# A change to a kernel

A Trainium2 kernel in raw Bass. Each change is traced through the code before it is run; then its result is given, and at the end why.

## The inputs

From the reference program:

~~~python
D_MODEL = 1024
BATCH = 1
SEQ = 1024
DEPTH = 2
CHUNK = 64
N_MIXERS = 2
EPS = 1e-6
SGU_BLOCK = 128
GMLP_HIDDEN = 2 * D_MODEL
SGU_GROUPS = 8
SGU_GROUP_DIM = GMLP_HIDDEN // SGU_GROUPS
N_HEADS = 16
HEAD_DIM = D_MODEL // N_HEADS
LEFT_CHUNKS = 8
BAND = (LEFT_CHUNKS + 1) * CHUNK
REL_MIN = -(CHUNK - 1)
REL_MAX = 128
N_REL = REL_MAX - REL_MIN + 1
D_FF = -(-(8 * D_MODEL) // (3 * 256)) * 256
N_A = (DEPTH + 1) // 2
N_B = DEPTH // 2
kernel_name = "hybrid_gmlp_chunkattn_trunk"
_drawn_inputs = setup_inputs
def setup_inputs(seed: int = 0) -> dict:
    key = jax.random.key(seed)
    ks = jax.random.split(key, 16)
    f32 = jnp.float32
    def nrm(k, shape, scale):
        return jax.random.normal(k, shape, f32) * scale
    return {
        "x": jax.random.normal(ks[0], (BATCH, SEQ, D_MODEL), f32),
        "norm_mix_g": 1.0 + nrm(ks[1], (DEPTH, D_MODEL), 0.05),
        "norm_ffn_g": 1.0 + nrm(ks[2], (DEPTH, D_MODEL), 0.05),
        "final_g": 1.0 + nrm(ks[3], (D_MODEL,), 0.05),
        "a_w_in": nrm(ks[4], (N_A, D_MODEL, 2 * GMLP_HIDDEN), D_MODEL ** -0.5),
        "a_v_gain": 1.0 + nrm(ks[5], (N_A, GMLP_HIDDEN), 0.05),
        "a_w_s": nrm(ks[6], (N_A, SGU_GROUPS, SGU_BLOCK, SGU_BLOCK), 0.5 * SGU_BLOCK ** -0.5),
        "a_b_s": 1.0 + nrm(ks[7], (N_A, SGU_GROUPS, SGU_BLOCK), 0.1),
        "a_w_out": nrm(ks[8], (N_A, GMLP_HIDDEN, D_MODEL), GMLP_HIDDEN ** -0.5),
        "b_w_qkv": nrm(ks[9], (N_B, D_MODEL, 3 * N_HEADS * HEAD_DIM), D_MODEL ** -0.5),
        "b_rel_bias": nrm(ks[10], (N_B, N_HEADS, N_REL), 0.5),
        "b_w_out": nrm(ks[11], (N_B, N_HEADS * HEAD_DIM, D_MODEL), (N_HEADS * HEAD_DIM) ** -0.5),
        "ffn_w_gate": nrm(ks[12], (DEPTH, D_MODEL, D_FF), D_MODEL ** -0.5),
        "ffn_w_up": nrm(ks[13], (DEPTH, D_MODEL, D_FF), D_MODEL ** -0.5),
        "ffn_w_down": nrm(ks[14], (DEPTH, D_FF, D_MODEL), D_FF ** -0.5),
    }
def setup_inputs(seed=0):
    import zlib
    import numpy as np
    out = dict(_drawn_inputs(seed))
    spreads = {}
    factors = {'a_v_gain': 4.039}
    for name, (base, spread) in spreads.items():
        noise = np.random.default_rng([zlib.crc32(name.encode()), seed]).standard_normal(out[name].shape)
        drawn = base * np.exp(spread * noise) if base else spread * noise
        out[name] = __import__('jax').numpy.asarray(drawn.astype(out[name].dtype))
    for name, factor in factors.items():
        out[name] = (out[name] * factor).astype(out[name].dtype)
    return out
~~~

## The kernel

This version passes the check below. Parts that the changes do not touch are left out, as marked.

~~~python
from contextlib import ExitStack
import concourse.bass as bass
from concourse import mybir
F32 = mybir.dt.float32
F32R = mybir.dt.float32r
ALU = mybir.AluOpType
ACT = mybir.ActivationFunctionType
P = 128
SEQ = 1024
D = 1024
KT = D // P
HALF = SEQ // 2
NH2 = SEQ // HALF
UNIT = 1024
CHUNK = 64
EPS = 1e-6
GMLP = 2 * D
GROUPS = 8
GDIM = GMLP // GROUPS
BLOCKS = SEQ // P
CB = GMLP // 512
HEADS = 16
HD = D // HEADS
PAIRS = HEADS // 2
LEFT = 8 * CHUNK // P
WIN = (LEFT + 1) * P
N_REL = 192
REV = WIN + P - 1
MASKED = -1e30
D_FF = 2816
CHUNKS = D_FF // (2 * P)
RAW = 2
RING = 6
U_V = CB * 4
U_G = GROUPS * 4
U_F = CHUNKS * 6
U_B = PAIRS * 4
B_V, B_G = 0, U_V
B_F1 = B_G + U_G
B_B = B_F1 + U_F
B_F2 = B_B + U_B
UNITS = B_F2 + U_F
def ge(eng, sem, value):
    if isinstance(value, int) and value <= 0:
        return
    eng.wait_ge(sem, value)
def repeat(eng, n, body):
    body(0, True, False)
    with eng.Fori(1, n - 1) as it:
        body(it, False, False)
    body(n - 1, False, True)
def trunk(nc, x_t, gains, v_gain, w_s_t, b_s, rel_rev, ident_d, w_units, out_t):
    v_scratch = nc.dram_tensor("v_scratch", [BLOCKS, P, GMLP], F32).ap()
    rel_scratch_t = nc.dram_tensor("rel_scratch", [HEADS, REV], F32)
    rel_scratch = rel_scratch_t.ap()
    with ExitStack() as ctx:
        def sb(name, shape, dt=F32, at=ctx):
            return at.enter_context(nc.sbuf_tensor(name, shape, dt))
        def sem(name):
            return ctx.enter_context(nc.semaphore(name))
        bank = [ctx.enter_context(nc.psum_tensor(f"bank{i}", [P, 512], F32)) for i in range(4)]
        scores = ctx.enter_context(nc.psum_tensor("scores", [P, 1024], F32))
        probs_t = ctx.enter_context(nc.psum_tensor("probs_t", [P, 1024], F32))
# ... lines 64 to 82 left out
        rowmax = sb("rowmax", [P, 2])
        negmax = sb("negmax", [P, 2])
# ... lines 85 to 102 left out
        q_hi = sb("q_hi", [P, SEQ], F32R)
        q_lo = sb("q_lo", [P, SEQ], F32R)
        k_hi = sb("k_hi", [P, SEQ], F32R)
        k_lo = sb("k_lo", [P, SEQ], F32R)
        vz_hi = sb("vz_hi", [P, BLOCKS, 2, P], F32R)
        vz_lo = sb("vz_lo", [P, BLOCKS, 2, P], F32R)
        bias = sb("bias", [P, 2, WIN])
        prob = [sb(f"prob{i}", [P, WIN]) for i in range(2)]
# ... lines 111 to 116 left out
        taken, step_begun = sem("taken"), sem("step_begun")
        small_in = sem("small_in")
        rel_in, rel_padded, rel_out = sem("rel_in"), sem("rel_padded"), sem("rel_out")
        x_in = [sem(f"x_in{h}") for h in range(NH2)]
        consts = sem("consts")
        raw_in = [sem(f"raw_in{i}") for i in range(RAW)]
        w_split = sem("w_split")
        v_used = sem("v_used")
        sq_done, acc_done, mean_done = sem("sq_done"), sem("acc_done"), sem("mean_done")
        std_done, rstd_done = sem("std_done"), sem("rstd_done")
        hn_full, hn_hi_done, hn_done = sem("hn_full"), sem("hn_hi_done"), sem("hn_done")
# ... lines 128 to 144 left out
        p_done, p_read = sem("p_done"), sem("p_read")
        p_hi = sem("p_hi")
        qk_done, biased, neg_done, exp_done = sem("qk_done"), sem("biased"), sem("neg_done"), sem("exp_done")
        inv_done, normed, t_done = sem("inv_done"), sem("normed"), sem("t_done")
        pt_hi_done, pt_lo_done, pv_done = sem("pt_hi_done"), sem("pt_lo_done"), sem("pv_done")
        o_hi_done, o_lo_done = sem("o_hi_done"), sem("o_lo_done")
        bias_in, bias_masked, vz_zero = sem("bias_in"), sem("bias_masked"), sem("vz_zero")
        y_full = sem("y_full")
        y_out = [sem(f"y_out{i}") for i in range(2)]
        def r32(ap):
            return ap.bitcast(F32)
        def toks(h):
            return slice(h * HALF, (h + 1) * HALF)
        NORMS = ["load", "G", "F1", "B", "F2"]
        EARLY = [5, 5, 5, KT, 5]
        def x_final(eng, n, h, k):
            before = NORMS[n]
            if before == "load":
                eng.wait_ge(x_in[h], 16)
            elif before == "B":
                eng.wait_ge(p_read, p_number(PAIRS - 1, f"out{h}", k, True) + 1)
            else:
                its = GROUPS if before == "G" else CHUNKS
                eng.wait_ge(hid[before].added, 16 * (its - 1) + 8 * h + k + 1)
        def mean_bank(n, h):
            return bank[4 + h] if NORMS[n] in ("load", "B") else bank[4 * h]
        P_BODY = 24
        def p_number(it, what, i=0, last=False):
            if isinstance(it, int) and it < 0:
                return i
            at = {"k": 0, "v": 2, "vt": 4, "out0": 6, "q": 14, "out1": 14 if last else 16}[what] + i
            return it * P_BODY + (2 + at)
        def flipped(ap):
            return ap.rearrange("p (t c) -> p t c", c=P)[:, :, ::-1]
        def tiled(ap):
            return ap.rearrange("p (t c) -> p t c", c=P)
        def p_bank(it, what, i=0, last=False):
            return bank[p_number(min(it, 0) if isinstance(it, int) else 0, what, i, last) % 3]
        def in_heads(vz, h, view=lambda ap: ap):
            return view(vz[:, 4 * h:4 * h + 4, :, :]).rearrange("p t a (b c) -> p t (a b) c", c=HD)[:, :, 0::3, :]
        def by_head(ap):
            return ap[:, :].rearrange("p (t a c) -> p t a c", t=4, a=2)
        block = ctx.enter_context(nc.Block())
        @block.sync
        def _(sp):
            def unit(u, r, split):
                ge(sp, w_split, split)
                src = w_units[u] if isinstance(u, int) else w_units[bass.ds(u, 1), :, :].rearrange("u p n -> (u p) n")
                sp.dma_start(raw[r][:, :], src).then_inc(raw_in[r], 16)
            sp.dma_start(gain[:, :, :], gains).then_inc(small_in, 16)
            sp.dma_start(vgain[:, :], v_gain).then_inc(small_in, 16)
            sp.dma_start(ident[:, :], ident_d).then_inc(small_in, 16)
            sp.dma_start(rel, rel_rev).then_inc(rel_in, 16)
            for h in range(NH2):
                sp.dma_start(x[:, :, toks(h)], x_t[:, :, toks(h)].rearrange("k p n -> p k n")).then_inc(x_in[h], 16)
            for r in range(RAW):
                unit(r, r, 0)
            sp.wait_ge(rel_padded, 3)
            sp.dma_start(rel_scratch, rel_pad).then_inc(rel_out, 16)
            with sp.Fori(1, UNITS // RAW) as j:
                for r in range(RAW):
                    unit(j * RAW + r, r, j * (2 * RAW) + (2 * r - 2 * RAW + 2))
            for h in range(NH2):
                for k in range(KT):
                    sp.wait_ge(y_full, h * KT + k + 1)
                    sp.dma_start(out_t[k][:, toks(h)], full[k % 2][:, :]).then_inc(y_out[k % 2], 16)
            for i in range(2):
                sp.wait_ge(y_out[i], 16 * KT)
        @block.gpsimd
        def _(pool):
            def split(u, r, loads, slot):
                pool.wait_ge(raw_in[r], loads)
                pool.sem_inc(taken)
                pool.tensor_scalar(w_hi[slot][:, :], raw[r][:, :], 1.0, 1.0, ALU.mult, ALU.mult).then_inc(w_split, 1)
                pool.wait_ge(w_split, u * 2 + 1)
                pool.tensor_tensor(w_lo[slot][:, :], raw[r][:, :], r32(w_hi[slot][:, :]),
                                   ALU.subtract).then_inc(w_split, 1)
            def units(base, count, per, used):
                def one(it):
                    for s in range(per):
                        used(it, s)
                        split(it * per + (base + s), (base + s) % RAW,
                              it * (16 * per // RAW) + 16 * ((base + s) // RAW + 1), s)
                one(0)
                with pool.Fori(1, count) as it:
                    one(it)
            def used_v(it, s):
                if s < 3:
# ... lines 233 to 235 left out
            def used_g(it, s):
                if isinstance(it, int):
                    pool.wait_ge(v_done, CB * BLOCKS)
                elif s < 2:
                    pool.wait_ge(hid["G"].mm, it * 4 + (s - 1))
                else:
                    pool.wait_ge(hid["G"].down, it * 16)
            def used_f(name):
                def used(it, s):
                    if not isinstance(it, int):
                        if s < 4:
                            pool.wait_ge(hid[name].mm, it * 4 + (s // 2 - 1))
                        else:
                            pool.wait_ge(hid[name].down, it * 16)
                    elif name == "F1":
                        if s < 2:
                            pool.wait_ge(hid["G"].mm, 4 * GROUPS - 1 + s)
                        else:
                            pool.wait_ge(hid["G"].down, 16 * GROUPS)
                    else:
                        pool.wait_ge(p_done, [p_number(PAIRS - 2, "out1", 7), p_number(PAIRS - 1, "k", 1),
                                              p_number(PAIRS - 1, "v", 1)][s] + 1 if s < 3
                                     else p_number(PAIRS - 1, "out1", 7, True) + 1)
                return used
            def used_b(it, s):
                if isinstance(it, int):
                    pool.wait_ge(hid["F1"].mm, 4 * CHUNKS - 1 + s // 2)
                elif s == 0:
                    pool.wait_ge(p_done, it * P_BODY + (2 - 2 * P_BODY + 24))
                else:
                    before = {1: ("k", 1), 2: ("v", 1), 3: ("q", 1)}[s]
                    pool.wait_ge(p_done, it * P_BODY + (p_number(0, *before) + 1 - P_BODY))
            units(B_V, CB, 4, used_v)
            units(B_G, GROUPS, 4, used_g)
            units(B_F1, CHUNKS, 6, used_f("F1"))
            units(B_B, PAIRS, 4, used_b)
            units(B_F2, CHUNKS, 6, used_f("F2"))
        @block.tensor
        def _(pe):
            def product(out, lhs, rhs, start, stop, signal=None):
                (lh, ll), (rh, rl) = lhs, rhs
                pe.matmul(out, lh, rh, start=start, stop=False)
                pe.matmul(out, lh, rl, start=False, stop=False)
                last = pe.matmul(out, ll, rh, start=False, stop=stop)
                if signal is not None:
                    last.then_inc(signal, 1)
            def w(slot, lo, hi):
                return w_hi[slot][:, lo:hi], w_lo[slot][:, lo:hi]
            def hn(k, sl):
                return hn_hi[:, k, sl], hn_lo[:, k, sl]
            def project(out, slot, unit, h, norm, signal=None):
                pe.wait_ge(w_split, unit * 2 + 2)
                for k in range(KT):
                    pe.wait_ge(hn_done, 16 * norm + 8 * h + k + 1)
                    product(out, w(slot, k * P, (k + 1) * P), hn(k, toks(h)), k == 0, k == KT - 1,
                            signal if k == KT - 1 else None)
            def mean(n, h):
                pe.wait_ge(acc_done, 7 * (NH2 * n + h) + 7)
                pe.matmul(mean_bank(n, h)[:, :], ones[:, :], acc[:, :], start=True, stop=True).then_inc(mean_done, 1)
            def v_block(it, first, last):
                for th in range(NH2):
                    for j in range(4):
                        pe.wait_ge(w_split, it * 8 + (2 * j + 2))
                        for kk in range(2):
                            k = 2 * j + kk
                            pe.wait_ge(hn_done, 8 * th + k + 1)
                            for t in range(4 * th, 4 * th + 4):
                                if k == 0:
                                    ge(pe, v_gelu, it * 8 + (t - 7))
                                end = t == 4 * th + 3 and kk == 1 and th == 1 and j < 3
                                product(bank[t][:, :], hn(k, slice(t * P, (t + 1) * P)), w(j, kk * 512, kk * 512 + 512),
                                        k == 0, k == KT - 1, v_done if k == KT - 1 else v_used if end else None)
            def hidden(name, u0, per, it, first, last, norm, event, hi, lo):
                s = hid[name]
                for j in range(4):
                    h, f = divmod(j, 2)
                    ge(pe, s.full, it * 4 + (j - 1))
                    event(it, h, f, s)
                    if first and j == 0:
                        mean(norm, 1)
                for h in range(NH2):
                    pe.wait_ge(v_gelu, CB * BLOCKS)
                    pe.wait_ge(s.lo, it * 4 + (2 * h + 2))
                    for n in range(KT):
                        d = 8 * h + n
                        ge(pe, s.added, it * 16 + (d - 3))
                        for f in range(2):
                            slot = per - 2 + f
                            if h == 0 and n == 0:
                                pe.wait_ge(w_split, (it * per + (u0 + slot)) * 2 + 2)
                            product(bank[4 + d % 4][:, :], w(slot, n * P, (n + 1) * P),
                                    (hi[:, f, toks(h)], lo[:, f, toks(h)]), f == 0, f == 1, s.down if f == 1 else None)
                        if last and h == 1 and n == 2:
                            mean(norm + 1, 0)
            def gmlp_event(it, h, f, s):
# ... lines 331 to 335 left out
                for t in range(4):
                    product(bank[2 * f][:, t * P:(t + 1) * P], (v_hi[:, t, ch], v_lo[:, t, ch]),
                            (ws_hi[:, :], ws_lo[:, :]), True, True, s.mm if t == 3 else None)
            def ffn_event(u0, norm):
                def event(it, h, f, s):
                    project(bank[2 * f][:, :], 2 * f, it * 6 + (u0 + 2 * f), h, norm)
                    project(bank[2 * f + 1][:, :], 2 * f + 1, it * 6 + (u0 + 2 * f + 1), h, norm, s.mm)
                return event
            def fill(it, what, i=0, last=False):
                ge(pe, p_read, p_number(it, what, i, last) - 2)
                return p_bank(it, what, i, last)
            def query_product(it, h, unit, slot):
                ge(pe, p_read, p_number(it, "q", h) - 2)
                project(p_bank(it, "q", h)[:, :], slot, unit, h, 2, p_done)
            def out_product(it, h, n, last, slot):
                out = fill(it, f"out{h}", n, last)
                product(out[:, :], w(slot, n * P, (n + 1) * P), (o_hi[:, :], o_lo[:, :]), True, True, p_done)
            def scores_of(it, s):
                i, head = divmod(s, 2)
                rows = slice(head * HD, (head + 1) * HD)
                if s == 0:
                    pe.wait_ge(p_read, p_number(it, "k", 1) + 1)
                ge(pe, biased, it * 16 + s)
                off = max(0, LEFT - i) * P
                tq = slice(i * P, (i + 1) * P)
                parts = ([(off, LEFT * P)] if off < LEFT * P else []) + [(LEFT * P, WIN)]
                for at, to in parts:
                    tk = slice((i - LEFT) * P + at, (i - LEFT) * P + to)
                    product(scores[:, at:to], (q_hi[rows, tq], q_lo[rows, tq]), (k_hi[rows, tk], k_lo[rows, tk]),
                            True, True, qk_done if to == WIN else None)
            def transpose_probs(it, s):
                i = s // 2
                pe.wait_ge(normed, it * 16 + (s + 1))
                ge(pe, pt_lo_done, it * 16 + s)
                for j in range(max(0, LEFT - i), LEFT + 1):
                    t = pe.transpose(probs_t[:, j * P:(j + 1) * P], prob[s % 2][:, j * P:(j + 1) * P], ident[:, :])
                t.then_inc(t_done, 1)
            def values(it, s):
                i, head = divmod(s, 2)
                pe.wait_ge(p_read, p_number(it, "vt", i // 4) + 1)
                pe.wait_ge(pt_lo_done, it * 16 + (s + 1))
                if s % 8 == 0:
# ... lines 378 to 385 left out
            def attention(it, first, last):
                u = it * 4 + B_B
                if first:
                    query_product(-1, 0, B_B, 0)
                    mean(2, 1)
                    query_product(-1, 1, B_B, 0)
                for h in range(NH2):
                    project(fill(it, "k", h)[:, :], 1, u + 1, h, 2, p_done)
                for m in range(19):
                    if m < 16:
                        scores_of(it, m)
                    if m < 2:
                        project(fill(it, "v", m)[:, :], 2, u + 2, m, 2, p_done)
                    if m == 2:
                        for h in range(NH2):
                            pe.wait_ge(p_read, p_number(it, "v", h) + 1)
                            out = fill(it, "vt", h)
                            for t in range(4):
                                tr = pe.transpose(out[:, t * P:(t + 1) * P], atmp[h][:, t * P:(t + 1) * P], ident[:, :])
                            tr.then_inc(p_done, 1)
                    if 0 <= m - 2 < 16:
                        transpose_probs(it, m - 2)
                    if 0 <= m - 3 < 16:
                        values(it, m - 3)
                    if m >= 11:
                        if m == 11:
                            pe.wait_ge(w_split, (u + (3 if last else 4)) * 2 + 2)
                            pe.wait_ge(o_lo_done, it * 2 + 1)
                        out_product(it, 0, m - 11, last, 3 if last else 0)
                if not last:
                    for h in range(NH2):
                        query_product(it, h, u + 3, 3)
                pe.wait_ge(o_lo_done, it * 2 + 2)
                for n in range(KT):
                    out_product(it, 1, n, last, 3 if last else 0)
                    if last and n == 2:
                        mean(3, 0)
            pe.wait_ge(small_in, 48)
            pe.wait_ge(consts, 1)
            mean(0, 0)
            mean(0, 1)
            repeat(pe, CB, v_block)
            def gmlp(it, first, last):
                hidden("G", B_G, 4, it, False, last, 0, gmlp_event, y_hi, y_lo)
            repeat(pe, GROUPS, gmlp)
            def ffn1(it, first, last):
                hidden("F1", B_F1, 6, it, first, last, 1, ffn_event(B_F1, 1), h_hi, h_lo)
            repeat(pe, CHUNKS, ffn1)
            repeat(pe, PAIRS, attention)
            pe.wait_ge(p_read, p_number(PAIRS - 1, "out1", 7, True) + 1)
            def ffn2(it, first, last):
                hidden("F2", B_F2, 6, it, first, last, 3, ffn_event(B_F2, 3), h_hi, h_lo)
            repeat(pe, CHUNKS, ffn2)
            mean(4, 1)
        @block.scalar
        def _(act):
# ... lines 442 to 454 left out
            def norm(n, h0_squares=True):
                for k in range(KT if h0_squares else 0):
                    square(n, 0, k)
                for k in range(EARLY[n]):
                    square(n, 1, k)
                std(n, 0)
                hi(n, 0)
                for k in range(EARLY[n], KT):
                    square(n, 1, k)
                std(n, 1)
                hi(n, 1)
# ... lines 466 to 523 left out
                def one(it, first, last):
                    s = hid[name]
                    for j in range(4):
                        f = j % 2
                        act.wait_ge(s.mm, it * 4 + (j + 1))
                        act.activation(atmp[f][:, :], bank[2 * f][:, :], ACT.Silu).then_inc(s.act, 1)
                        hi_of_event(s, it, j, h_hi)
                    if last:
                        norm(n)
                return one
            def load_bias(pair):
                act.dma_start(bias[:, :, :], bass.AP(rel_scratch_t, pair * (2 * REV), [[1, P], [REV, 2], [1, WIN]])
                              ).then_inc(bias_in, 16)
            def p_hi_part(it, what, i, dst, src=None, scale=1.0):
                act.wait_ge(p_done, p_number(it, what, i) + 1)
                act.activation(dst, src if src is not None else p_bank(it, what, i)[:, :], ACT.Copy,
                               scale=scale).then_inc(p_hi, 1)
            def attention(it, first, last):
                if first:
                    load_bias(0)
                    for h in range(NH2):
                        p_hi_part(-1, "q", h, flipped(q_hi[:, toks(h)]), tiled(p_bank(-1, "q", h)[:, :]), HD ** -0.5)
                for h in range(NH2):
                    p_hi_part(it, "k", h, k_hi[:, toks(h)])
                for m in range(19):
                    if m == 2:
                        for h in range(NH2):
                            p_hi_part(it, "vt", h, in_heads(vz_hi, h), by_head(p_bank(it, "vt", h)))
                    if 0 <= m - 2 < 16:
                        s = m - 2
                        off = max(0, LEFT - s // 2) * P
                        act.wait_ge(t_done, it * 16 + (s + 1))
                        ge(act, pv_done, it * 16 + (s - 1))
                        act.activation(pt_hi[s % 2][:, off:], probs_t[:, off:WIN], ACT.Copy).then_inc(pt_hi_done, 1)
                    if m < 16:
                        off = max(0, LEFT - m // 2) * P
                        act.wait_ge(neg_done, it * 16 + (m + 1))
                        act.activation(prob[m % 2][:, off:], prob[m % 2][:, off:], ACT.Exp,
                                       bias=negmax[:, m % 2:m % 2 + 1],
                                       accum_out=rowsum[:, m % 2:m % 2 + 1]).then_inc(exp_done, 1)
                    if m == 15 and not last:
                        load_bias(it + 1)
                    if m in (10, 18):
                        act.wait_ge(pv_done, it * 16 + (8 if m == 10 else 16))
                        if m == 18:
                            act.wait_ge(p_done, p_number(it, "out0", 7) + 1)
                        act.activation(flipped(o_hi[:, :]), tiled(bank[3][:, :]), ACT.Copy).then_inc(o_hi_done, 1)
                if not last:
                    for h in range(NH2):
                        p_hi_part(it, "q", h, flipped(q_hi[:, toks(h)]), tiled(p_bank(it, "q", h)[:, :]), HD ** -0.5)
                else:
                    norm(3)
            act.wait_ge(consts, 1)
            norm(0)
            act.wait_ge(hn_done, 16)
            repeat(act, CB, v_block)
            act.wait_ge(v_sum, CB)
            act.activation(rv[:, :], ssq[:, :], ACT.Sqrt, bias=eps[:, 0:1], scale=1.0 / GMLP).then_inc(rv_std, 1)
            for r in range(4):
                act.wait_ge(v_out[r], 2 * CB * 16)
# ... lines 584 to 593 left out
        def _(dve):
            def add_squares(n, h, k):
                base = 7 * (NH2 * n + h)
                dve.wait_ge(sq_done, 8 * (NH2 * n + h) + k + 1)
                ge(dve, acc_done, base + k - 1)
                dve.tensor_tensor(acc[:, :], acc[:, :], atmp[k % 2][:, :], ALU.add).then_inc(acc_done, 1)
            def inverse(n, h):
                dve.wait_ge(std_done, NH2 * n + h + 1)
                dve.reciprocal(rstd[h][:, :], rstd[h][:, :]).then_inc(rstd_done, 1)
                dve.wait_ge(rstd_done, NH2 * n + h + 1)
# ... lines 604 to 617 left out
            def norm(n, add=lambda h, k: None, h0_added=False):
                for k in range(KT):
                    if not h0_added:
                        add(0, k)
                    if k:
                        add_squares(n, 0, k)
                for k in range(EARLY[n]):
                    add(1, k)
                    if k:
                        add_squares(n, 1, k)
                inverse(n, 0)
                for k in range(KT):
                    normed_tile(n, 0, k)
                for k in range(EARLY[n], KT):
                    add(1, k)
                    add_squares(n, 1, k)
                inverse(n, 1)
                for k in range(KT):
                    normed_tile(n, 1, k)
            vst = [atmp[0], atmp[1], full[0], full[1]]
            def v_block(it, first, last):
                for t in range(BLOCKS):
                    dve.wait_ge(v_gelu, it * 8 + (t + 1))
                    ge(dve, v_ssq, it * 8 + t)
                    if t == 0:
                        ge(dve, v_sum, it * 1)
                    dve.tensor_tensor_reduce(mixed[:, :], vst[t % 4][:, :], vst[t % 4][:, :], 1.0, 0.0, ALU.mult,
                                             ALU.add, ssq_part[:, t:t + 1]).then_inc(v_ssq, 1)
                dve.wait_ge(v_ssq, it * 8 + 8)
                dve.tensor_tensor(ssq[:, :], ssq[:, :], ssq_part[:, :], ALU.add).then_inc(v_sum, 1)
# ... lines 648 to 692 left out
                def one(it, first, last):
                    s = hid[name]
                    for j in range(4):
                        f = j % 2
                        dve.wait_ge(s.act, it * 4 + (j + 1))
                        split_product(s, it, j, h_lo, h_hi, atmp[f][:, :], bank[2 * f + 1][:, :])
                    all_adds(s, it, last, n)
                return one
            def p_lo_part(it, what, i, number, dst, hi_part, src=None):
                src = src if src is not None else p_bank(it, what, i)[:, :]
                dve.wait_ge(p_hi, it * 6 + (2 + number))
                dve.tensor_tensor(dst, src, hi_part, ALU.subtract).then_inc(p_read, 1)
            def query_lo(it, h):
                dve.wait_ge(p_hi, it * 6 + (2 + 5 + h))
                dve.scalar_tensor_tensor(flipped(q_lo[:, toks(h)]), tiled(p_bank(it, "q", h)[:, :]), HD ** -0.5,
                                         flipped(r32(q_hi[:, toks(h)])), ALU.mult, ALU.subtract).then_inc(p_read, 1)
            def mask_bias(it):
                dve.wait_ge(bias_in, (it + 1) * 16)
                dve.memset(bias[CHUNK:P, :, WIN - CHUNK:WIN], MASKED).then_inc(bias_masked, 1)
                dve.memset(bias[0:CHUNK, :, 0:CHUNK], MASKED).then_inc(bias_masked, 1)
            def attention(it, first, last):
                def out_add(h, n):
                    dve.wait_ge(p_done, p_number(it, f"out{h}", n, last) + 1)
                    dve.tensor_tensor(x[:, n, toks(h)], p_bank(it, f"out{h}", n, last)[:, :], x[:, n, toks(h)],
                                      ALU.add).then_inc(p_read, 1)
                if first:
                    for part in (vz_hi, vz_lo):
                        for head in range(2):
                            dve.memset(r32(part[:, :, head, (1 - head) * HD:(2 - head) * HD]), 0.0).then_inc(vz_zero, 1)
                    for h in range(NH2):
                        query_lo(-1, h)
                    mask_bias(0)
                for h in range(NH2):
                    p_lo_part(it, "k", h, 1 + h, k_lo[:, toks(h)], r32(k_hi[:, toks(h)]))
                for m in range(19):
                    if m < 16:
                        off = max(0, LEFT - m // 2) * P
                        c = slice(m % 2, m % 2 + 1)
                        dve.wait_ge(qk_done, it * 16 + (m + 1))
                        if m == 0:
                            dve.wait_ge(bias_masked, it * 2 + 2)
                        ge(dve, t_done, it * 16 + (m - 1))
                        dve.sem_inc(step_begun)
                        dve.tensor_tensor_reduce(prob[m % 2][:, off:], scores[:, off:WIN], bias[:, m % 2, off:],
                                                 1.0, -3.0e38, ALU.add, ALU.max, rowmax[:, c]).then_inc(biased, 1)
                        dve.wait_ge(biased, it * 16 + (m + 1))
                        dve.tensor_scalar(negmax[:, c], rowmax[:, c], -1.0, None, ALU.mult).then_inc(neg_done, 1)
                    if 0 <= m - 1 < 16:
                        s = m - 1
                        off = max(0, LEFT - s // 2) * P
# ... lines 743 to 745 left out
                        dve.wait_ge(inv_done, it * 16 + (s + 1))
                        dve.tensor_scalar(prob[s % 2][:, off:], prob[s % 2][:, off:], rowinv[:, c], None,
                                          ALU.mult).then_inc(normed, 1)
                    if m < 2:
                        dve.wait_ge(p_done, p_number(it, "v", m) + 1)
                        dve.tensor_copy(atmp[m][:, :], p_bank(it, "v", m)[:, :]).then_inc(p_read, 1)
                    if m == 2:
                        for h in range(NH2):
# ... lines 754 to 758 left out
                        dve.wait_ge(pt_hi_done, it * 16 + (s + 1))
                        dve.tensor_tensor(pt_lo[s % 2][:, off:], probs_t[:, off:WIN], r32(pt_hi[s % 2][:, off:]),
                                          ALU.subtract).then_inc(pt_lo_done, 1)
                    if m in (10, 18):
                        dve.wait_ge(o_hi_done, it * 2 + (1 if m == 10 else 2))
                        dve.tensor_tensor(flipped(o_lo[:, :]), tiled(bank[3][:, :]), flipped(r32(o_hi[:, :])),
                                          ALU.subtract).then_inc(o_lo_done, 1)
                    if m >= 11:
                        out_add(0, m - 11)
                if not last:
                    for h in range(NH2):
                        query_lo(it, h)
                    for n in range(KT):
                        out_add(1, n)
                    mask_bias(it + 1)
                else:
                    norm(3, out_add, h0_added=True)
            dve.memset(ones[:, :], 1.0 / D)
            dve.memset(eps[:, :], EPS)
            dve.memset(ssq[:, :], 0.0)
# ... lines 779 to 795 left out
def kernel(x, norm_mix_g, norm_ffn_g, final_g, a_w_in, a_v_gain, a_w_s, a_b_s, a_w_out, b_w_qkv, b_rel_bias,
# ... lines 797 to 807 left out
    units = np.empty((UNITS, P, UNIT), np.float32)
    at = 0
    def put(unit):
        nonlocal at
        units[at] = unit
# ... lines 813 to 827 left out
    for pair in range(PAIRS):
# ... lines 829 to 846 left out
    ins = [nc.dram_tensor(name + "_in", t.shape, F32, kind="ExternalInput").ap() for name, t in arrays.items()]
    out = nc.dram_tensor("out_t", (KT, P, SEQ), F32, kind="ExternalOutput").ap()
# ... lines 849 to 852 left out
~~~

## The check

Each version is built for the chip and then run in the instruction-level simulator with its race detector on. The run must end, and the outputs must be finite and agree with the reference within bounds. A version can fail by a data race, a semaphore race, a deadlock, NaN or inf, wrong values, a read of memory that it has not written, or a refusal by the build. The simulator fills memory that was never written with NaN and refuses most reads of bytes that still belong to an earlier tile. The race detector takes semaphore waits and drains, with what follows from them, as order. Queue order serves between TensorE's matmuls and transposes, except in the row-tile case below; on another engine it does not order a compute instruction's write after an earlier compute instruction's read, whatever the distance. It also counts as data races, when nothing orders them, two engines on one PSUM bank and 32-partition quadrant, reads included; two matmuls from different row tiles of one tiling mode into one bank and quadrant; and two Pool instructions in which different Q7 cores both read or both write the same 16 partitions, the cores being counted from each operand's start partition. A wait on an engine's compute instruction covers its earlier compute instructions. Most reads of SBUF or PSUM bytes last written under another tensor's name are refused, padding included.

## Change 1, to the kernel above

~~~diff
--- before.py
+++ after.py
@@ -25,6 +25,8 @@
 LEFT = 8 * CHUNK // P
 WIN = (LEFT + 1) * P
 N_REL = 192
+SHIFT = P
+SPLIT = 512 - SHIFT
 REV = WIN + P - 1
 MASKED = -1e30
 D_FF = 2816
@@ -117,7 +119,7 @@
         taken, step_begun = sem("taken"), sem("step_begun")
         small_in = sem("small_in")
         rel_in, rel_padded, rel_out = sem("rel_in"), sem("rel_padded"), sem("rel_out")
-        x_in = [sem(f"x_in{h}") for h in range(NH2)]
+        x_in = [[sem(f"x_in{h}_{k}") for k in range(KT)] for h in range(NH2)]
         consts = sem("consts")
         raw_in = [sem(f"raw_in{i}") for i in range(RAW)]
         w_split = sem("w_split")
@@ -156,30 +158,48 @@
         def toks(h):
             return slice(h * HALF, (h + 1) * HALF)
         NORMS = ["load", "G", "F1", "B", "F2"]
-        EARLY = [5, 5, 5, KT, 5]
+        EARLY = [0, 5, 5, KT, 5]
         def x_final(eng, n, h, k):
             before = NORMS[n]
             if before == "load":
-                eng.wait_ge(x_in[h], 16)
+                eng.wait_ge(x_in[h][k], 16)
             elif before == "B":
-                eng.wait_ge(p_read, p_number(PAIRS - 1, f"out{h}", k, True) + 1)
+                eng.wait_ge(p_read, p_number(PAIRS - 1, f"out{h}", k) + 1)
             else:
                 its = GROUPS if before == "G" else CHUNKS
                 eng.wait_ge(hid[before].added, 16 * (its - 1) + 8 * h + k + 1)
         def mean_bank(n, h):
             return bank[4 + h] if NORMS[n] in ("load", "B") else bank[4 * h]
-        P_BODY = 24
-        def p_number(it, what, i=0, last=False):
-            if isinstance(it, int) and it < 0:
-                return i
-            at = {"k": 0, "v": 2, "vt": 4, "out0": 6, "q": 14, "out1": 14 if last else 16}[what] + i
-            return it * P_BODY + (2 + at)
+        def out_events(name, lo, hi):
+            return [((name, n), n % 2) for n in range(lo, hi)]
+        order = {-1: [(("q", 0), 2), (("q", 1), 0)]}
+        for pair in range(PAIRS):
+            order[pair] = [(("k", 0), 0), (("k", 1), 1), (("v", 0), 2), (("v", 1), 0), (("vt", 0), 1), (("vt", 1), 2)]
+            if pair:
+                order[pair] += out_events("out1p", 0, KT)
+            if pair < PAIRS - 1:
+                order[pair] += out_events("out0", 0, 4) + [(("q", 0), 2)] + out_events("out0", 4, KT) + [(("q", 1), 2)]
+            else:
+                order[pair] += out_events("out0", 0, KT) + out_events("out1", 0, KT)
+        plan = [(pair, event, b) for pair in order for event, b in order[pair]]
+        number = {(pair, event): n for n, (pair, event, b) in enumerate(plan)}
+        before = {(pair, event): max([m for m in range(n) if plan[m][2] == b], default=-1)
+                  for n, (pair, event, b) in enumerate(plan)}
+        bank_of = {(pair, event): bank[b] for pair, event, b in plan}
+        P_BODY = len(order[1])
+        def by_pair(table, it, event):
+            if isinstance(it, int):
+                return table[it, event]
+            assert all(table[pair, event] == table[1, event] + (pair - 1) * P_BODY for pair in range(1, PAIRS - 1))
+            return it * P_BODY + (table[1, event] - P_BODY)
+        def p_number(it, what, i=0):
+            return by_pair(number, it, (what, i))
+        def p_bank(it, what, i=0):
+            return bank_of[it if isinstance(it, int) else 1, (what, i)]
         def flipped(ap):
             return ap.rearrange("p (t c) -> p t c", c=P)[:, :, ::-1]
         def tiled(ap):
             return ap.rearrange("p (t c) -> p t c", c=P)
-        def p_bank(it, what, i=0, last=False):
-            return bank[p_number(min(it, 0) if isinstance(it, int) else 0, what, i, last) % 3]
         def in_heads(vz, h, view=lambda ap: ap):
             return view(vz[:, 4 * h:4 * h + 4, :, :]).rearrange("p t a (b c) -> p t (a b) c", c=HD)[:, :, 0::3, :]
         def by_head(ap):
@@ -191,14 +211,17 @@
                 ge(sp, w_split, split)
                 src = w_units[u] if isinstance(u, int) else w_units[bass.ds(u, 1), :, :].rearrange("u p n -> (u p) n")
                 sp.dma_start(raw[r][:, :], src).then_inc(raw_in[r], 16)
+            def load_x(h):
+                for k in range(KT):
+                    sp.dma_start(x[:, k, toks(h)], x_t[k][:, toks(h)]).then_inc(x_in[h][k], 16)
+            load_x(0)
             sp.dma_start(gain[:, :, :], gains).then_inc(small_in, 16)
             sp.dma_start(vgain[:, :], v_gain).then_inc(small_in, 16)
             sp.dma_start(ident[:, :], ident_d).then_inc(small_in, 16)
             sp.dma_start(rel, rel_rev).then_inc(rel_in, 16)
-            for h in range(NH2):
-                sp.dma_start(x[:, :, toks(h)], x_t[:, :, toks(h)].rearrange("k p n -> p k n")).then_inc(x_in[h], 16)
             for r in range(RAW):
                 unit(r, r, 0)
+            load_x(1)
             sp.wait_ge(rel_padded, 3)
             sp.dma_start(rel_scratch, rel_pad).then_inc(rel_out, 16)
             with sp.Fori(1, UNITS // RAW) as j:
@@ -253,18 +276,14 @@
                         else:
                             pool.wait_ge(hid["G"].down, 16 * GROUPS)
                     else:
-                        pool.wait_ge(p_done, [p_number(PAIRS - 2, "out1", 7), p_number(PAIRS - 1, "k", 1),
-                                              p_number(PAIRS - 1, "v", 1)][s] + 1 if s < 3
-                                     else p_number(PAIRS - 1, "out1", 7, True) + 1)
+                        pool.wait_ge(p_done, p_number(PAIRS - 1, *[("out1p", 7), ("k", 1), ("v", 1), ("out1", 7)][min(s, 3)]) + 1)
                 return used
             def used_b(it, s):
                 if isinstance(it, int):
                     pool.wait_ge(hid["F1"].mm, 4 * CHUNKS - 1 + s // 2)
-                elif s == 0:
-                    pool.wait_ge(p_done, it * P_BODY + (2 - 2 * P_BODY + 24))
-                else:
-                    before = {1: ("k", 1), 2: ("v", 1), 3: ("q", 1)}[s]
-                    pool.wait_ge(p_done, it * P_BODY + (p_number(0, *before) + 1 - P_BODY))
+                else:
+                    last_use = [("out1p", 7), ("k", 1), ("v", 1), ("q", 1)][s]
+                    pool.wait_ge(p_done, it * P_BODY + (p_number(1, *last_use) + 1 - 2 * P_BODY))
             units(B_V, CB, 4, used_v)
             units(B_G, GROUPS, 4, used_g)
             units(B_F1, CHUNKS, 6, used_f("F1"))
@@ -295,6 +314,8 @@
             def v_block(it, first, last):
                 for th in range(NH2):
                     for j in range(4):
+                        if first and th == 0 and j == 2:
+                            mean(0, 1)
                         pe.wait_ge(w_split, it * 8 + (2 * j + 2))
                         for kk in range(2):
                             k = 2 * j + kk
@@ -341,14 +362,20 @@
                     project(bank[2 * f][:, :], 2 * f, it * 6 + (u0 + 2 * f), h, norm)
                     project(bank[2 * f + 1][:, :], 2 * f + 1, it * 6 + (u0 + 2 * f + 1), h, norm, s.mm)
                 return event
-            def fill(it, what, i=0, last=False):
-                ge(pe, p_read, p_number(it, what, i, last) - 2)
-                return p_bank(it, what, i, last)
-            def query_product(it, h, unit, slot):
-                ge(pe, p_read, p_number(it, "q", h) - 2)
-                project(p_bank(it, "q", h)[:, :], slot, unit, h, 2, p_done)
-            def out_product(it, h, n, last, slot):
-                out = fill(it, f"out{h}", n, last)
+            def fill(it, what, i=0):
+                ge(pe, p_read, by_pair(before, it, (what, i)) + 1)
+                return p_bank(it, what, i)
+            def query_part(it, h, k, unit, slot):
+                if k == 0:
+                    fill(it, "q", h)
+                    pe.wait_ge(w_split, unit * 2 + 2)
+                pe.wait_ge(hn_done, 16 * 2 + 8 * h + k + 1)
+                product(p_bank(it, "q", h)[:, :], w(slot, k * P, (k + 1) * P), hn(k, toks(h)), k == 0, k == KT - 1,
+                        p_done if k == KT - 1 else None)
+            def out_product(it, name, n, slot):
+                out = fill(it, name, n)
+                if name == "out1p":
+                    pe.wait_ge(o_lo_done, it * 2)
                 product(out[:, :], w(slot, n * P, (n + 1) * P), (o_hi[:, :], o_lo[:, :]), True, True, p_done)
             def scores_of(it, s):
                 i, head = divmod(s, 2)
@@ -358,10 +385,10 @@
                 ge(pe, biased, it * 16 + s)
                 off = max(0, LEFT - i) * P
                 tq = slice(i * P, (i + 1) * P)
-                parts = ([(off, LEFT * P)] if off < LEFT * P else []) + [(LEFT * P, WIN)]
+                parts = ([(off, SPLIT)] if off < SPLIT else []) + [(max(off, SPLIT), WIN)]
                 for at, to in parts:
                     tk = slice((i - LEFT) * P + at, (i - LEFT) * P + to)
-                    product(scores[:, at:to], (q_hi[rows, tq], q_lo[rows, tq]), (k_hi[rows, tk], k_lo[rows, tk]),
+                    product(scores[:, SHIFT + at:SHIFT + to], (q_hi[rows, tq], q_lo[rows, tq]), (k_hi[rows, tk], k_lo[rows, tk]),
                             True, True, qk_done if to == WIN else None)
             def transpose_probs(it, s):
                 i = s // 2
@@ -386,12 +413,16 @@
             def attention(it, first, last):
                 u = it * 4 + B_B
                 if first:
-                    query_product(-1, 0, B_B, 0)
-                    mean(2, 1)
-                    query_product(-1, 1, B_B, 0)
+                    for h in range(NH2):
+                        for k in range(KT):
+                            query_part(-1, h, k, B_B, 0)
+                        if h == 0:
+                            mean(2, 1)
                 for h in range(NH2):
                     project(fill(it, "k", h)[:, :], 1, u + 1, h, 2, p_done)
                 for m in range(19):
+                    if 0 <= m - 2 < 16:
+                        transpose_probs(it, m - 2)
                     if m < 16:
                         scores_of(it, m)
                     if m < 2:
@@ -403,27 +434,29 @@
                             for t in range(4):
                                 tr = pe.transpose(out[:, t * P:(t + 1) * P], atmp[h][:, t * P:(t + 1) * P], ident[:, :])
                             tr.then_inc(p_done, 1)
-                    if 0 <= m - 2 < 16:
-                        transpose_probs(it, m - 2)
+                    if 8 <= m < 16 and not last:
+                        query_part(it, 0, m - 8, u + 3, 3)
                     if 0 <= m - 3 < 16:
                         values(it, m - 3)
+                    if 2 <= m < 10 and not first:
+                        out_product(it, "out1p", m - 2, 0)
                     if m >= 11:
                         if m == 11:
                             pe.wait_ge(w_split, (u + (3 if last else 4)) * 2 + 2)
                             pe.wait_ge(o_lo_done, it * 2 + 1)
-                        out_product(it, 0, m - 11, last, 3 if last else 0)
+                        out_product(it, "out0", m - 11, 3 if last else 0)
                 if not last:
-                    for h in range(NH2):
-                        query_product(it, h, u + 3, 3)
+                    for k in range(KT):
+                        query_part(it, 1, k, u + 3, 3)
+                    return
                 pe.wait_ge(o_lo_done, it * 2 + 2)
                 for n in range(KT):
-                    out_product(it, 1, n, last, 3 if last else 0)
-                    if last and n == 2:
+                    out_product(it, "out1", n, 3)
+                    if n == 2:
                         mean(3, 0)
             pe.wait_ge(small_in, 48)
             pe.wait_ge(consts, 1)
             mean(0, 0)
-            mean(0, 1)
             repeat(pe, CB, v_block)
             def gmlp(it, first, last):
                 hidden("G", B_G, 4, it, False, last, 0, gmlp_event, y_hi, y_lo)
@@ -432,7 +465,7 @@
                 hidden("F1", B_F1, 6, it, first, last, 1, ffn_event(B_F1, 1), h_hi, h_lo)
             repeat(pe, CHUNKS, ffn1)
             repeat(pe, PAIRS, attention)
-            pe.wait_ge(p_read, p_number(PAIRS - 1, "out1", 7, True) + 1)
+            pe.wait_ge(p_read, p_number(PAIRS - 1, "out1", 7) + 1)
             def ffn2(it, first, last):
                 hidden("F2", B_F2, 6, it, first, last, 3, ffn_event(B_F2, 3), h_hi, h_lo)
             repeat(pe, CHUNKS, ffn2)
@@ -565,12 +598,13 @@
                         load_bias(it + 1)
                     if m in (10, 18):
                         act.wait_ge(pv_done, it * 16 + (8 if m == 10 else 16))
-                        if m == 18:
-                            act.wait_ge(p_done, p_number(it, "out0", 7) + 1)
+                        if m == 18 or not first:
+                            act.wait_ge(p_done, p_number(it, "out0" if m == 18 else "out1p", 7) + 1)
                         act.activation(flipped(o_hi[:, :]), tiled(bank[3][:, :]), ACT.Copy).then_inc(o_hi_done, 1)
+                    if m == 15 and not last:
+                        p_hi_part(it, "q", 0, flipped(q_hi[:, toks(0)]), tiled(p_bank(it, "q", 0)[:, :]), HD ** -0.5)
                 if not last:
-                    for h in range(NH2):
-                        p_hi_part(it, "q", h, flipped(q_hi[:, toks(h)]), tiled(p_bank(it, "q", h)[:, :]), HD ** -0.5)
+                    p_hi_part(it, "q", 1, flipped(q_hi[:, toks(1)]), tiled(p_bank(it, "q", 1)[:, :]), HD ** -0.5)
                 else:
                     norm(3)
             act.wait_ge(consts, 1)
@@ -711,9 +745,9 @@
                 dve.memset(bias[CHUNK:P, :, WIN - CHUNK:WIN], MASKED).then_inc(bias_masked, 1)
                 dve.memset(bias[0:CHUNK, :, 0:CHUNK], MASKED).then_inc(bias_masked, 1)
             def attention(it, first, last):
-                def out_add(h, n):
-                    dve.wait_ge(p_done, p_number(it, f"out{h}", n, last) + 1)
-                    dve.tensor_tensor(x[:, n, toks(h)], p_bank(it, f"out{h}", n, last)[:, :], x[:, n, toks(h)],
+                def out_add(name, h, n):
+                    dve.wait_ge(p_done, p_number(it, name, n) + 1)
+                    dve.tensor_tensor(x[:, n, toks(h)], p_bank(it, name, n)[:, :], x[:, n, toks(h)],
                                       ALU.add).then_inc(p_read, 1)
                 if first:
                     for part in (vz_hi, vz_lo):
@@ -725,18 +759,6 @@
                 for h in range(NH2):
                     p_lo_part(it, "k", h, 1 + h, k_lo[:, toks(h)], r32(k_hi[:, toks(h)]))
                 for m in range(19):
-                    if m < 16:
-                        off = max(0, LEFT - m // 2) * P
-                        c = slice(m % 2, m % 2 + 1)
-                        dve.wait_ge(qk_done, it * 16 + (m + 1))
-                        if m == 0:
-                            dve.wait_ge(bias_masked, it * 2 + 2)
-                        ge(dve, t_done, it * 16 + (m - 1))
-                        dve.sem_inc(step_begun)
-                        dve.tensor_tensor_reduce(prob[m % 2][:, off:], scores[:, off:WIN], bias[:, m % 2, off:],
-                                                 1.0, -3.0e38, ALU.add, ALU.max, rowmax[:, c]).then_inc(biased, 1)
-                        dve.wait_ge(biased, it * 16 + (m + 1))
-                        dve.tensor_scalar(negmax[:, c], rowmax[:, c], -1.0, None, ALU.mult).then_inc(neg_done, 1)
                     if 0 <= m - 1 < 16:
                         s = m - 1
                         off = max(0, LEFT - s // 2) * P
@@ -746,6 +768,19 @@
                         dve.wait_ge(inv_done, it * 16 + (s + 1))
                         dve.tensor_scalar(prob[s % 2][:, off:], prob[s % 2][:, off:], rowinv[:, c], None,
                                           ALU.mult).then_inc(normed, 1)
+                    if m < 16:
+                        off = max(0, LEFT - m // 2) * P
+                        c = slice(m % 2, m % 2 + 1)
+                        dve.wait_ge(qk_done, it * 16 + (m + 1))
+                        if m == 0:
+                            dve.wait_ge(bias_masked, it * 2 + 2)
+                        ge(dve, t_done, it * 16 + (m - 1))
+                        dve.sem_inc(step_begun)
+                        dve.tensor_tensor_reduce(prob[m % 2][:, off:], scores[:, SHIFT + off:SHIFT + WIN],
+                                                 bias[:, m % 2, off:], 1.0, -3.0e38, ALU.add, ALU.max,
+                                                 rowmax[:, c]).then_inc(biased, 1)
+                        dve.wait_ge(biased, it * 16 + (m + 1))
+                        dve.tensor_scalar(negmax[:, c], rowmax[:, c], -1.0, None, ALU.mult).then_inc(neg_done, 1)
                     if m < 2:
                         dve.wait_ge(p_done, p_number(it, "v", m) + 1)
                         dve.tensor_copy(atmp[m][:, :], p_bank(it, "v", m)[:, :]).then_inc(p_read, 1)
@@ -759,20 +794,21 @@
                         dve.wait_ge(pt_hi_done, it * 16 + (s + 1))
                         dve.tensor_tensor(pt_lo[s % 2][:, off:], probs_t[:, off:WIN], r32(pt_hi[s % 2][:, off:]),
                                           ALU.subtract).then_inc(pt_lo_done, 1)
+                    if m == 15 and not last:
+                        query_lo(it, 0)
+                    if 2 <= m < 10 and not first:
+                        out_add("out1p", 1, m - 2)
                     if m in (10, 18):
                         dve.wait_ge(o_hi_done, it * 2 + (1 if m == 10 else 2))
                         dve.tensor_tensor(flipped(o_lo[:, :]), tiled(bank[3][:, :]), flipped(r32(o_hi[:, :])),
                                           ALU.subtract).then_inc(o_lo_done, 1)
                     if m >= 11:
-                        out_add(0, m - 11)
+                        out_add("out0", 0, m - 11)
                 if not last:
-                    for h in range(NH2):
-                        query_lo(it, h)
-                    for n in range(KT):
-                        out_add(1, n)
                     mask_bias(it + 1)
-                else:
-                    norm(3, out_add, h0_added=True)
+                    query_lo(it, 1)
+                else:
+                    norm(3, lambda h, n: out_add("out1", 1, n), h0_added=True)
             dve.memset(ones[:, :], 1.0 / D)
             dve.memset(eps[:, :], EPS)
             dve.memset(ssq[:, :], 0.0)
~~~

### Trace

1. The hunks, in order.
 - New constants: `SHIFT` = 128, `SPLIT` = 384.
 - `x_in` becomes 2 x 8 semaphores.
 - `EARLY[0]` goes from 5 to 0, and `x_final` waits per tile.
 - The `p_number` arithmetic becomes the tables `order`, `number`, `before` and `bank_of` over banks 0 to 2.
 - SP loads x per (h, k), with half 1 after the first two weight units.
 - Pool's `used_f` and `used_b` waits are renamed.
 - PE: `mean(0, 1)` moves into the first `v_block`; `fill`, `query_part` and `out_product` are rewritten; `scores` moves by 128 columns; transposes come before scores; `out1` of a pair moves into the next pair as `out1p`.
 - ScalarE and VectorE follow that order.

2. Scores geometry. WIN = 640. With off = 0 the parts are (0, 384) and (384, 640), written to columns 128..512 and 512..768. With off = 384 the only part is 512..768; with off = 512 it is 640..768. No matmul crosses column 512, the bank edge. VectorE reads `scores[:, SHIFT + off:SHIFT + WIN]`, exactly those columns. This closes.

3. Event order on PE for a middle pair: k0, k1, v0 (m=0), v1 (m=1), vt0, vt1 (m=2), out1p 0..7 (m=2..9), out0 0..3 (m=11..14). At m=15 `query_part(it, 0, 7, ...)` precedes `out_product(it, "out0", 4)`, so q0 comes next, then out0 4..7, then q1. That is 6+8+4+1+4+1 = 24 events, the length of `order[1]`. Pair 0 has 16 events, numbered 2..17, and pair 1 starts at 18. VectorE reads in the same order: `query_lo(it, 0)` at m=15 precedes `out_add("out0", 0, 4)`, and `query_lo(it, 1)` comes last. The counts agree.

4. Does bank reuse hold? k0 of a middle pair uses bank 0, last used by out0 6 of the pair before; k1 follows out0 7 in bank 1; v0 follows q1 in bank 2. `fill` waits for `before + 1` reads. q0 accumulates in bank 2 over m=8..15, and everything between vt1 and q0 uses banks 0 and 1. The offsets repeat from pair 1 on, so the assertion in `by_pair` holds. For pair 0, k0 waits for q1 and v0 for q0.

5. Is `mean(0, 1)` safe in its new place? It targets `bank[5]`, while th=0 products use banks 0..3. The th=1 products wait for `hn_done` of at least 9, which comes after the statistic of half 1. The bank is free. The operand `acc` depends on `pe.wait_ge(acc_done, 7 * (NH2 * n + h) + 7)`, which for n=0, h=1 is 14. That count needs a check against its producer.

6. The producer is VectorE's `norm(0)`. The call itself is in left-out lines, but this norm must run, because PE waits for its `acc_done` and `hn_done`. The first loop, for h=0, runs `if k: add_squares(n, 0, k)`, giving 7 increments, so `acc_done` = 7. The second is `for k in range(EARLY[n])`, now range(0), so it runs nothing. Then come `inverse(0, 0)` and eight `normed_tile` calls. The third is `for k in range(EARLY[n], KT)` with `add(1, k)` and `add_squares(n, 1, k)`, carrying no `if k` guard. Before the change it ran k=5..7; now it runs k=0..7.

7. Does k=0 do real work there? `add_squares(0, 1, 0)` has base = 7. It waits for `sq_done` of 9 and `acc_done` of 6, issues `acc += atmp[0]`, and raises `acc_done` from 7 to 8. The design counts 7 adds per half: base is `7 * (NH2 * n + h)` and the mean waits for base + 7. Half 1 now gives 8 adds and ends at 15. The body of `square` is left out, so what it puts where for k=0 is not settled here; the extra add does not depend on it.

8. Next trip, k=1: `dve.wait_ge(sq_done, 10)`, then `ge(dve, acc_done, base + k - 1)`, which is 7. That value was reached by the last add of half 0. The add for k=0, immediately before on the same engine, brings 8 only on completion. So the add for k=1 reads and writes `acc` with no wait covering the k=0 write. `sq_done` belongs to ScalarE's squares and shows nothing about this add. Could VectorE's queue order serve? The Trainium skill's VectorE page states that the DRAIN does not make a same-engine read-after-write safe without a semaphore. This access is unordered.

9. The lag persists. k=2 waits for 8 while k=1 brings 9, and k=7 waits for 13 while k=6 brings 14. PE's `mean(0, 1)` waits for 14, met by k=6, while the k=7 add still writes `acc`. That is a second unordered pair, PE read against VectorE write. Later norms inherit a count one too high.

10. Could this hang instead? An excess increment only satisfies `wait_ge` early, and no printed wait asks for fewer. All `acc_done` increments shown come from VectorE, so no second incrementer competes. A wrong sum could follow too, since the design adds no square for k=0 from `atmp[0]`, but it would be seen only at the output.

11. Remaining places. `x_in[h][k]` gets one DMA of 16, and `x_final` waits for 16. Act's `norm` runs squares for k=0..7 in its last loop, one for each k as intended. In `used_b`, s=0 waits for the previous pair's out1p 7; for it=1 the formula gives 18+13+1-48+24 = 8, and number 7 is pair 0's vt1, after the initial queries read slot 0. `out1p` 0 waits for `o_lo_done` of 2·it, the previous pair's second half. The overwrite of `o_hi` at m=10 waits for `out1p` 7. These close.

12. Weighing. The attention rewrite stands up on the printed lines. The `EARLY[0] = 0` edit sends k=0 through an unguarded add, and the k=1 add on `acc` is then unordered after it on every schedule, in the very first norm. The forecast is a data race on `acc`, well before any output comparison.

Verdict before the run: it fails with a data race (chance of passing: 4 in 100).

### Result

The version failed with a data race.

~~~text
RaceCondition: Single-core race (core 0)
READ(atmp0) without proper synchronization with prior op WRITE(atmp0) which is Activation instruction #20, but this READ is only synchronized with Activation instructions through #18.
Prior Instruction I-7140 : ACT Activation wait:S[acc_done]>=7 out=[dt.float32@atmp0_set:[[512, 128], [1, 512]]] in=[dt.float32@x_set+2560:[[8192, 128], [1, 512]], 0, 1, 0] func=ActivationFunctionType.Square  update:S[sq_done]++1
Current Instruction I-8391 : DVE TensorTensor wait:S[acc_done]>=6 out=[dt.float32@acc_set:[[512, 128], [1, 512]]] in=[dt.float32@acc_set:[[512, 128], [1, 512]], dt.float32@atmp0_set:[[512, 128], [1, 512]]] op=AluOpType.add  update:S[acc_done]++1
~~~

## Trying a fix

Steps 6 and 7 found this fault: I-8391 is the extra add for k=0, waiting `acc_done`>=6. It reads atmp0 against I-7140, whose offset 2560 marks half 1's k=2 square. A repair must skip only that add, through the first two loops' `if k:` guard.

~~~diff
--- before.py
+++ after.py
@@ -665,5 +665,6 @@
                 for k in range(EARLY[n], KT):
                     add(1, k)
-                    add_squares(n, 1, k)
+                    if k:
+                        add_squares(n, 1, k)
                 inverse(n, 1)
                 for k in range(KT):
~~~

Half 1 of the first norm again has seven adds, k=1..7, waiting for 7 to 13 and ending `acc_done` at 14, the count that `mean(0, 1)` awaits. Other norms start this loop at 5 or later and keep their adds. No wait becomes unreachable. The risk lies in the attention reordering, which this early race hid; its printed event counts, banks and weight slots agree, but the left-out waits remain unseen. Chance of passing: 85 in 100.

The patched version stopped with an error in the simulator.

~~~text
ValueError: sem-ge-reg wait on semaphore #175 (p_done) compares with register Pool_tmp_501 = -4, which the hardware reads as unsigned 4294967292. A wait value must be between 0 and 2147483647.
~~~

### A second try, on top of the first

The first fault no longer shows; the run now stops on another that it hid. For `("k", 1)`, `used_b` waits for `it * P_BODY + (p_number(1, *last_use) + 1 - 2 * P_BODY)`. Pair 1's k1 is number 19, so `it` = 1 gives 24+20-48 = -4, the printed value; `("v", 1)` would give -2. The change's `last_use` formula assumes 24 events in pair 0, which has 16: its k1 and v1 are numbers 3 and 5, needing counts of 4 and 6. Slot 3 gives 18, correct for number 17. A repair must cover those uses for every pair. Slot 0 already waits for `("out1p", 7)`, giving 8 for pair 0 and a point after k1 and v1 later. Reusing it for slots 1 and 2 avoids peeling a trip and adds no later point, since Pool passes that wait first.

~~~diff
--- before.py
+++ after.py
@@ -283,5 +283,5 @@
                     pool.wait_ge(hid["F1"].mm, 4 * CHUNKS - 1 + s // 2)
                 else:
-                    last_use = [("out1p", 7), ("k", 1), ("v", 1), ("q", 1)][s]
+                    last_use = ("q", 1) if s == 3 else ("out1p", 7)
                     pool.wait_ge(p_done, it * P_BODY + (p_number(1, *last_use) + 1 - 2 * P_BODY))
             units(B_V, CB, 4, used_v)
~~~

Slots 0 to 2 wait for 8 at `it` = 1 and 24 more on each trip; slot 3 starts at 18. All are positive and cover the last reads of the weights being replaced. The repeated wait cannot add a deadlock, because slot 0 needs it already. The remaining risk is the rewritten attention pipeline, probably not fully run before this stop, with left-out waits around `values` and the `atmp` buffers. Chance of passing: 80 in 100.

The patched version passed the check.

The run confirms both repairs together: seven adds for half 1 and `used_b` waits of 8, 8, 8 and 18 at `it` = 1; it was not made on a chip. This cures both faults. Slots 1 and 2 repeat a wait that Pool has already passed, so no overlap is given up. The first forecast's "weight slots agree" was false: slots 1 and 2 got -4 and -2. No other place to mend shows.

## Why change 1 failed

Two rules decide the case. The first is the checker's: a write and another access to the same bytes from two engines must be ordered by a semaphore wait or a drain, or by what follows from them. Before the change, `EARLY[0]` = 5 kept k=0 in the second loop, behind `if k:`, so the unguarded loop began at 5. Likely the k=0 square goes straight to `acc` (`square` is left out), which is why the handshake expects no add for it. After the change the unguarded loop starts at 0, and its extra add reads `atmp0`, while ScalarE's k=2 square, which writes `atmp0`, waits only for `acc_done` of 7, reached before that add.

The second is that a wait value held in a register may not be negative: by the message, the hardware reads -4 as 4294967292, a count that `p_done` does not reach. The old `used_b` formula was safe because pair 0 had the same 24-event numbering as the later pairs, so `it` = 1 gave 2, 4, 6 and 18. With `out1` moved out, pair 0 has 16 events, and stepping back 24 from pair 1's k1 or v1 lands before the first event.

A chip would be harmed by the first fault too: the engines are independent, an eighth add goes into `acc`, and `mean(0, 1)` can start on 14 while an add is still to land (not run).

The trace in hindsight. The forecast was right. Steps 6 and 7 decided it. The reported pair is ScalarE's write against VectorE's read of `atmp0`; step 12's "data race on `acc`" is a further consequence, not the pair reported. Step 7 left `square` open, and the message settles that k=2 of half 1 writes `atmp0` once seven adds are counted.
Step 1's "renamed" is false for `used_b`: at it=1, s=1 the old formula waits for 4, and the new one changes that value. Step 11's "These close", and with it step 12's "stands up", is false for `used_b`, where only s=0 was computed; the run after the first try was refused on the value for s=1. The order itself was not missing: the s=0 wait for 8 on Pool covers pair 0's k1 and v1 (numbers 3 and 5).

To carry over. When a constant that splits a loop moves to 0, check whether the second part carries the first-trip guard, and recount its semaphore increments and buffer readers from k=0. When the first pair's event list differs in length from the loop body, compute every slot's extrapolated wait at the first loop trip.
